# A change to a kernel

A Trainium2 kernel in raw Bass. Each change is traced through the code before it is run; then its result is given, and at the end why.

## The inputs

From the reference program:

~~~python
D_MODEL = 1024
BATCH = 1
SEQ = 512
DEPTH = 1
N_MIXERS = 4
QBLOCK = 128
NORM_EPS = 1e-6
NEG_BIG = -1e30
F32 = jnp.float32
DA_HEADS = 8
DA_HEAD_DIM = 64
DA_IN_WIDTH = 3 * DA_HEADS * 2 * DA_HEAD_DIM
NSA_HEADS = 16
NSA_KV_GROUPS = 2
NSA_HEAD_DIM = 64
NSA_QBLOCK = 64
CMP_BLOCK = 32
CMP_STRIDE = 16
CMP_HIDDEN = 256
SEL_BLOCK = 64
N_SELECT = 8
WINDOW = 512
NSA_IN_WIDTH = NSA_HEADS * NSA_HEAD_DIM + 6 * NSA_KV_GROUPS * NSA_HEAD_DIM + 3 * NSA_HEADS
GDN_HEADS = 8
GDN_HEAD_DIM = 128
GDN_CHUNK = 64
GDN_IN_WIDTH = 4 * GDN_HEADS * GDN_HEAD_DIM + 2 * GDN_HEADS
CONV_WIDTH = 4
LRU_WIDTH = D_MODEL
LRU_BLOCKS = 4
LRU_C = 8.0
N_GROUPS = 4
EXPERTS_PER_GROUP = 4
N_EXPERTS = N_GROUPS * EXPERTS_PER_GROUP
TOP_K_IN_GROUP = 2
D_EXPERT = 512
CTX_LEN = 256
GRID_W = 64
F_WIDTH = D_MODEL // 2
F_GROUPS = 4
F_GROUP_DIM = F_WIDTH // F_GROUPS
HEAD_DIM = 64
NA_WIDTH = D_MODEL - F_WIDTH
NA_HEADS = NA_WIDTH // HEAD_DIM
MIX_WIDTH = F_WIDTH + NA_WIDTH
WIN_ROWS_MAX = 8
def setup_inputs(seed=0):
    out = dict(first_inputs(seed))
    for name, value in second_inputs(seed + 1).items():
        if name != "x":
            out[name + "_2"] = value
    return out
def setup_inputs(seed=0):
    import zlib
    import numpy as np
    out = dict(_drawn_inputs(seed))
    spreads = {}
    factors = {'norm_ffn': 2.993,
     'da_q_norm': 4.668,
     'da_k_norm': 3.983,
     'da_lambda_q1': 2.874,
     'da_lambda_k2': 7.724,
     'da_subln': 3.412,
     'moe_b_group': 4.564,
     'moe_b_router': 8.0,
     'ctx_2': 2.855,
     'norm_g_2': 7.559,
     'b_ada_2': 3.702,
     'q_norm_g_2': 8.0,
     'k_norm_g_2': 8.0,
     'rel_bias_2': 40.174}
    for name, (base, spread) in spreads.items():
        noise = np.random.default_rng([zlib.crc32(name.encode()), seed]).standard_normal(out[name].shape)
        drawn = base * np.exp(spread * noise) if base else spread * noise
        out[name] = jnp.asarray(drawn.astype(out[name].dtype))
    for name, factor in factors.items():
        out[name] = (out[name] * factor).astype(out[name].dtype)
    return out
~~~

## The kernel

This version passes the check below. Parts that the changes do not touch are left out, as marked.

~~~python
from contextlib import ExitStack
import numpy as np
import concourse.bass as bass
from concourse import mybir
ALU = mybir.AluOpType
ACT = mybir.ActivationFunctionType
AX = mybir.AxisListType
F32 = mybir.dt.float32
I32 = mybir.dt.int32
U32 = mybir.dt.uint32
P = 128
SEQ, D = 512, 1024
TT = SEQ // P
KD = D // P
LAST = SEQ - P
EPS = 1e-6
HEADS, DH = 8, 64
CH = 512
QK_CHUNKS = 4
LAMBDA_INIT = 0.2
BIG = 1e30
GROUPS, PER_GROUP = 4, 4
# ... lines 23 to 33 stand in the diff
CT = CTX // P
GRID = 64
ROWS_G = SEQ // GRID
H2 = 8
W2 = 512
QC, KC = 16, 32
KEY_COL = [0, 8, 24, 32]
# ... lines 41 to 46 left out
W_IN, W_OUT, W_MOE = 0, (6, 9), 10
# ... lines 48 to 60 left out
def attention_steps(i):
    first, second = 2 * i, 2 * i + 1
    turned, rest = divmod(first - 12, HEADS)
    turned = turned if 0 <= turned < TT - 1 and rest == 0 else None
    todo = []
# ... lines 66 to 96 left out
def tail_steps(s):
    todo = []
    for name, at in (("o_raw0", 5), ("o_raw1", 9), ("o_mean", 10), ("o_norm", 11), ("x_add0", 19), ("x_add1", 23)):
        t, rest = divmod(s - at, HEADS)
        if 0 <= t < TT and rest == 0 and (name != "o_norm" or t == TT - 1):
            todo.append((name, t))
    if s == HEADS * TT + 3:
        todo.append(("ctx", 0))
    if HEADS * TT + 7 <= s < HEADS * TT + 11:
        todo.append(("cxT", s - HEADS * TT - 7))
    if s == HEADS * TT + 6:
        todo.append(("norm2_first", 0))
    if s == HEADS * TT + 8:
        todo.append(("norm2", 0))
    if HEADS * TT + 11 <= s < HEADS * TT + 15:
        todo.append(("xT2", s - HEADS * TT - 11))
    return todo
# ... lines 114 to 146 stand in the diff
SEVEN = ("q1", "k0", "k1"), ("v", "q", "u", "ng", "fg")
HALF = SEQ // 2
PRODUCTS = [("A11", "B11"), ("A12", "B21"), ("S2", "T2"), ("S1", "T1"), ("S3", "T3"), ("S4", "B22"), ("A22", "T4")]
# ... lines 150 to 169 left out
def mixer_steps(i):
    first, second = 2 * i, 2 * i + 1
    c = i // 2 - 1 if i >= 2 and i % 2 == 0 else None
    todo = []
# ... lines 174 to 194 left out
def build(nc, ctx, A, out):
    def sb(name, shape, dt=F32):
        return ctx.enter_context(nc.sbuf_tensor(name, shape, dt))
    def sem(name):
        return ctx.enter_context(nc.semaphore(name))
# ... lines 200 to 202 left out
    buf_c = sb("buf_c", [P, 4096])
    buf_d = sb("buf_d", [P, 4096])
    ring = sb("ring", [P, SLOTS, 4096])
    s_buf = sb("s_buf", [P, 2, 2, 512])
# ... lines 207 to 211 left out
    ones = sb("ones", [P, P])
# ... lines 213 to 237 left out
    r_a = sb("r_a", [P, TT, EXPERTS])
    r_b = sb("r_b", [P, TT, 4])
    r_c = sb("r_c", [P, TT, 4])
# ... lines 241 to 247 stand in the diff
    full_tiles = sb("full_tiles", [P, 4, EXPERTS])
    weight = sb("weight", [P, 2, TT])
    row_f = sb("row_f", [P, 2, TT])
    iota16 = sb("iota16", [P, 16])
    prio = sb("prio", [P, 4])
    row_i = sb("row_i", [P, 2, TT], I32)
    tok_i = sb("tok_i", [P, TT], I32)
    spill_i = sb("spill_i", [P, SPILL + 1], I32)
    place_f = sb("place_f", [P, 2, TT])
# ... lines 257 to 269 left out
    zeros = s_buf[:, 1, 1, P:2 * P]
# ... lines 271 to 273 left out
    slots_iota = s_buf[:, 1, 0, 0:P]
    sub_from = s_buf[:, 1, 0, P:P + SUB_SETS]
# ... lines 276 to 282 stand in the diff
    xs = buf_a[:, :].rearrange("p (t d) -> p t d", t=TT)
    v = xs
# ... lines 285 to 296 left out
    hid = buf_c[:, 3072:4096].rearrange("p (b f) -> p b f", b=2)
# ... lines 298 to 340 left out
    full = {c: [sem(f"{c}_full{i}") for i in range(2)] for c in ("sc", "tp", "mm")}
    free = {c: [sem(f"{c}_free{i}") for i in range(2)] for c in ("sc", "tp", "mm")}
    bufs = {"sc": SC, "tp": TP, "mm": MM}
    turn = {}
    count = {"sc": 0, "tp": 0, "mm": 0}
    def book(c, *key):
        turn[(c, *key)] = count[c]
        count[c] += 1
# ... lines 349 to 355 left out
        if place in ADA_ROWS_BEHIND:
# ... lines 357 to 396 left out
    for name, m in moe_steps():
        if name in ("gate", "up"):
            book("mm", name, m)
        elif name == "hid":
# ... lines 401 to 406 stand in the diff
        book("sc", "last", t)
    for i, item in enumerate(PROJ2):
# ... lines 409 to 413 left out
                book("tp", "x3T", 2 * x3_tile_in(*item) + b)
        book("mm", *item)
        if i >= 1 and PROJ2[i - 1] in QK2:
            book("tp", "qkT2", QK2.index(PROJ2[i - 1]))
# ... lines 418 to 446 left out
    def buf(c, n):
        return bufs[c][n % 2]
# ... lines 449 to 461 left out
    def claim(eng, c, n, more=0):
        if n >= 2:
            eng.wait_ge(free[c][n % 2], more + n // 2)
    def filled(eng, c, n, more=0):
        eng.wait_ge(full[c][n % 2], more + (n // 2 + 1))
    def drained(eng, c, n, more=0):
        eng.wait_ge(free[c][n % 2], more + (n // 2 + 1))
    def fill(ins, c, n):
        ins.then_inc(full[c][n % 2], 1)
    def drain(ins, c, n):
        ins.then_inc(free[c][n % 2], 1)
# ... lines 473 to 493 left out
    xs2_ready = sem("xs2_ready")
    w_rt_ready = sem("w_rt_ready")
# ... lines 496 to 501 stand in the diff
    x_first = [sem(f"x_first{j}") for j in range(4)]
    iota_ready = sem("iota_ready")
    pick_ready = sem("pick_ready")
    xg_ready = [sem(f"xg_ready{b}") for b in range(2)]
    y_stored = [sem(f"y_stored{b}") for b in range(2)]
# ... lines 507 to 513 left out
    spill_ready = sem("spill_ready")
# ... lines 515 to 548 left out
    def spill_count(eng):
        eng.wait_ge(spill_ready, 1)
# ... lines 551 to 553 left out
    def _(sp):
        def load(i, src, k=KD):
            dst = ring[:, i % SLOTS, :].rearrange("p (k n) -> p k n", k=k)
            sp.dma_start(dst, src).then_inc(w_landed[i % SLOTS], 16)
# ... lines 558 to 585 left out
        with nc.allow_non_contiguous_dma(reason="small vectors laid along partitions"):
# ... lines 587 to 593 left out
            sp.dma_start(b_rt[:, GROUPS:20], A["moe_b_router"].broadcast_to([P, EXPERTS])).then_inc(late_loaded, 16)
# ... lines 595 to 599 left out
        load(W_IN + 5, w_in[:, :, 5 * CH:6 * CH])
# ... lines 601 to 607 left out
        for c in range(2):
            load(W_OUT[c], w_out[:, :, c * CH:(c + 1) * CH])
        def matrix(m, e):
            name = ("moe_w_gate", "moe_w_up", "moe_w_down")[m]
# ... lines 612 to 618 stand in the diff
                filled(sp, "mm", turn["mm", ("gate", "up")[m], n])
        filled(sp, "tp", turn["tp", "ada_rows", ADA_CHUNKS - 1])
# ... lines 621 to 627 stand in the diff
                filled(sp, "sc", turn["sc", "scores", TT * HEADS - 1])
                for t in range(CT):
                    sp.dma_start(cx[:, t, :], A["ctx_2"][0, t * P:(t + 1) * P, :]).then_inc(ctx_loaded[t], 16)
# ... lines 631 to 641 left out
                filled(sp, "sc", turn["sc", "cv"])
            elif i in (2, 5):
# ... lines 644 to 650 stand in the diff
                with sp.If(spills > o):
                    e = sp.value_load(spill_i[0:1, bass.ds(o, 1)], min_val=0, max_val=EXPERTS - 1)
                    for m, (k, dst) in enumerate(((KD, ring[:, 1, :]), (KD, ring[:, 2, :]), (FC, ring[:, 1, :]))):
# ... lines 654 to 657 left out
                        sp.dma_start(dst.rearrange("p (k n) -> p k n", k=k), matrix(m, e)).then_inc(spill_w, 16)
        def load2(name, src, k=KD, n=512):
            i, _ = slot_of[name]
            sp.dma_start(ring[:, i, 0:k * n].rearrange("p (k n) -> p k n", k=k), src).then_inc(w_landed[i], 16)
# ... lines 662 to 671 stand in the diff
                else:
                    sp.wait_ge(product_done[1], 7 * (c - 3))
            load2(name, w_in2[:, :, PARTS[name] * W2:(PARTS[name] + 1) * W2])
            if name == "f_in":
                filled(sp, "sc", turn["sc", "down", SETS - 1])
# ... lines 677 to 711 left out
    def _(pe):
        mm, transpose = nc.tensor.matmul, nc.tensor.transpose
# ... lines 714 to 754 left out
        def seven_products(f, j):
            what = SEVEN[f][j]
            w = w_half(what)
            for step, (left, right) in enumerate(PRODUCTS, 1):
                before, b_step = divmod(7 * j + step - 1 - 6, 7)
                if before >= 0 and b_step == 0:
                    pe.wait_ge(p1_copied[f], before + 1)
                elif before >= 0:
                    pe.wait_ge(sum_done[f], 7 * before + SUMS_BEHIND[b_step])
# ... lines 764 to 793 left out
        for i in (0, 1, 2, 3, 16, 17):
# ... lines 795 to 818 left out
            if i == 2:
                pe.wait_ge(diag_ready, 1)
                mm(bank(0, 0, 6), ones[:], part["c11"], start=True, stop=True).then_inc(rstd_row_ready, 1)
            work_behind("unit", i)
        for s in range(ATTENTION_STEPS):
            for name, m in attention_steps(s):
# ... lines 825 to 836 left out
                elif name == "scores":
# ... lines 838 to 844 left out
                    for c in range(2):
                        rows = slice(c * DH, (c + 1) * DH)
# ... lines 847 to 934 left out
        for c in range(2):
            n = turn["mm", "g_x", c]
            claim(pe, "mm", n)
            fill(mm(buf("mm", n), ones[:], o_sb[:, c * 512:(c + 1) * 512], start=True, stop=True), "mm", n)
        cv_products(0, 4)
        n = turn["mm", "places"]
        claim(pe, "mm", n)
        pe.wait_ge(sel_ready, 1)
        pe.wait_ge(pool_consts, 3)
        for i in range(TT + 1):
            last = mm(buf("mm", n)[:, 0:(TT + 1) * 16], tri[:] if i == 0 else ones[:],
                      sel_pad[:, TT - i:2 * TT + 1 - i, :], start=(i == 0), stop=(i == TT))
        fill(last, "mm", n)
        cv_products(4, 8)
        n = turn["mm", "ids"]
# ... lines 950 to 956 stand in the diff
        def gate_or_up(m, s):
            n = turn["mm", ("gate", "up")[m], s]
            claim(pe, "mm", n)
            pe.wait_ge(x_ready, s + 1)
            tiles = [moe_tile(s, j) for j in range(4)]
            x_part = xsT[:, s % 4, :].rearrange("p (j k n) -> p j k n", j=4, k=KD)
            for q, r in (tiles[0], tiles[3]):
                landed(moe_load(q, m, r))
            for k in range(KD):
                for j, (q, r) in enumerate(tiles):
                    rows = slice(SUB * j, SUB * (j + 1))
                    last = mm(buf("mm", n)[rows, :], x_part[:, j, k, :], slot(moe_load(q, m, r))[:, k, :],
                              start=(k == 0), stop=(k == KD - 1))
            fill(last, "mm", n)
        def hid_transposes(s):
            drained(pe, "mm", turn["mm", "up", s])
# ... lines 973 to 975 left out
        def down(s):
            n = turn["sc", "down", s]
            claim(pe, "sc", n)
            drained(pe, "tp", turn["tp", "hid", s])
            tiles = [moe_tile(s, j) for j in range(4)]
            for q, r in (tiles[0], tiles[3]):
                landed(moe_load(q, 2, r))
            for m in range(2):
                for f in range(FC):
                    for j, (q, r) in enumerate(tiles):
                        rows = slice(SUB * j, SUB * (j + 1))
                        last = mm(buf("sc", n)[rows, m, :], hidT[:, s % 3, f * P + SUB * j:f * P + SUB * (j + 1)],
                                  slot(moe_load(q, 2, r), FC)[:, f, m * CH:(m + 1) * CH],
                                  start=(f == 0), stop=(f == FC - 1))
            fill(last, "sc", n)
        for name, s in moe_steps():
            if name == "gate":
                gate_or_up(0, s)
            elif name == "up":
                gate_or_up(1, s)
            elif name == "hid":
# ... lines 997 to 1002 stand in the diff
                for i in range(2 * TT):
                    c, t = i % 2, i // 2
                    pe.wait_ge(last_ready, i + 1)
                    last = mm(buf("mm", n)[:, t * P:(t + 1) * P], slot_pick[:, c * TT + t, :], ident[:],
                              start=(c == 0), stop=(c == 1))
                fill(last, "mm", n)
        spills = spill_count(pe)
        with pe.If(spills > 0):
            for s in (SETS - 2, SETS - 1):
                drained(pe, "tp", turn["tp", "hid", s])
                drained(pe, "sc", turn["sc", "down", s])
# ... lines 1014 to 1050 left out
        def last_rows(t):
            n = turn["sc", "last", t]
            claim(pe, "sc", n)
            if t == 0:
                drained(pe, "mm", turn["mm", "last_T"])
                drained(pe, "sc", turn["sc", "down", SETS - 1])
# ... lines 1057 to 1125 left out
        for s in range(MIXER_STEPS):
            for name, m in mixer_steps(s):
                c, g = divmod(m, 4)
                if name == "scores":
# ... lines 1130 to 1133 left out
                    for hh in range(2):
                        rows = slice(hh * DH, (hh + 1) * DH)
# ... lines 1136 to 1219 left out
    def _(act):
        S = nc.scalar
# ... lines 1222 to 1373 left out
        def y_copy(s):
# ... lines 1375 to 1379 left out
            if s >= 2:
                act.wait_ge(y_stored[s % 2], 16 * (s // 2))
            drain(S.copy(y_sb[:, s % 2, :].rearrange("p (m n) -> p m n", m=2), buf("sc", n)), "sc", n)
            drained(act, "sc", n)
            act.dma_start(y_d[s * P:(s + 1) * P, :], y_sb[:, s % 2, :]).then_inc(y_stored[s % 2], 16)
        for name, s in moe_steps():
            if name == "gate":
                n = turn["mm", "gate", s]
                filled(act, "mm", n)
                if s >= PASSES:
                    drained(act, "mm", turn["mm", "up", s - PASSES])
                ins = S.activation(sg[:, s % 3, :], buf("mm", n), ACT.Silu)
                drain(ins, "mm", n)
            elif name == "hid":
                n = turn["tp", "hid", s]
                filled(act, "tp", n)
                drain(S.copy(hidT[:, s % 3, :], buf("tp", n)), "tp", n)
            elif name == "down":
                y_copy(s)
            elif name == "last_T":
                n = turn["mm", "last_T"]
                filled(act, "mm", n)
# ... lines 1402 to 1408 stand in the diff
                with act.If(spills > o):
                    act.wait_ge(spill_pe, 4 * o + 3)
# ... lines 1411 to 1417 left out
                    act.dma_start(y_d[bass.ds(o * P + SETS * P, P), :], y_sb[:, 0, :]).then_inc(spill_y, 16)
# ... lines 1419 to 1474 left out
        def silu(n, dst, src):
            th, ch = Q_BLOCKS[n]
            rows = dst[:, 2 * ch:2 * ch + 2, th * HALF:(th + 1) * HALF]
            S.activation(rows, src.rearrange("p (f n) -> p f n", f=2), ACT.Silu).then_inc(gate_done, 1)
# ... lines 1479 to 1541 left out
    def _(dve):
        V = nc.vector
        links = [0]
        def link(ins):
            links[0] += 1
            ins.then_inc(dve_done, 1)
            dve.wait_ge(dve_done, links[0])
# ... lines 1549 to 1563 left out
        def ada_out(c):
# ... lines 1565 to 1574 left out
            if c < 4:
                dst = (mod_sh if c < 2 else mod_g)[:, :, cols]
                ins = V.tensor_tensor(dst, turned[:, :, 0:2].rearrange("p k b -> p b k"),
                                      added.unsqueeze(1).to_broadcast([P, 2, 4]), ALU.add)
            else:
                ins = V.tensor_tensor(gate_col[:, cols], turned[:, :, 0], added, ALU.add)
# ... lines 1581 to 1585 left out
        def first_lambda():
            dve.wait_ge(late_loaded, 10 * 16)
            link(V.tensor_tensor(lam_pr[:], lam_in[:, 0:2, :], lam_in[:, 2:4, :], ALU.mult))
            V.tensor_reduce(lam[:, 0:2], lam_pr[:], AX.X, ALU.add).then_inc(lam_sum, 1)
# ... lines 1590 to 1656 left out
        def scale_rows(t):
            filled(dve, "mm", turn["mm", "proj", t])
            dve.wait_ge(rstd_row_ready, 1)
            rows = hT[:, :, t * P:(t + 1) * P]
# ... lines 1661 to 1690 left out
        for j in range(3):
            at = 4 * j + 4
# ... lines 1693 to 1726 left out
        V.scalar_tensor_tensor(out=mod_g[:], in0=mod_g[:], scalar=1.0, in1=norm_g[:].unsqueeze(1).to_broadcast([P, 2, KD]),
                               op0=ALU.add, op1=ALU.mult).then_inc(mod_ready, 1)
# ... lines 1729 to 1736 left out
        V.tensor_tensor(w_rt[:], w_rt[:], gain2[:].unsqueeze(2).to_broadcast([P, KD, 20]), ALU.mult).then_inc(w_rt_ready, 1)
# ... lines 1738 to 1752 left out
        for s in range(ATTENTION_STEPS):
            for name, m in attention_steps(s):
# ... lines 1755 to 1763 left out
                        last = V.tensor_tensor_reduce(out=s_buf[:, b, c, 0:w], in0=buf("sc", n)[:, c, 0:w],
                                                      in1=dist[:, 512 - w:512], scale=-2.0 ** -(h + 1), scalar=3.0e38,
                                                      op0=ALU.add, op1=ALU.min, accum_out=nmx[:, b, c:c + 1])
                    drain(last, "sc", n)
                elif name == "pd":
# ... lines 1769 to 1775 left out
                    V.scalar_tensor_tensor(out=pd[:, b, 0:w], in0=s_buf[:, b, 1, 0:w], scalar=ratio[:, b, 1:2],
                                           in1=s_buf[:, b, 0, 0:w], op0=ALU.mult, op1=ALU.add).then_inc(pd_ready, 1)
# ... lines 1778 to 1801 left out
                    drain(V.tensor_tensor(xt, xt, buf("mm", n), ALU.add), "mm", n)
# ... lines 1803 to 1811 left out
                elif name == "norm2":
# ... lines 1813 to 1815 left out
                    V.tensor_tensor(gate_diag, ident[:].unsqueeze(1).to_broadcast([P, KD, P]),
                                    gate_col[:].unsqueeze(2).to_broadcast([P, KD, P]), ALU.mult).then_inc(gate_ready, 1)
# ... lines 1818 to 1820 left out
                    drain(V.tensor_copy(xT2[:, 2 * m + 1, 0:LAST], buf("tp", n)[:, 0:LAST]), "tp", n)
# ... lines 1822 to 1824 left out
        drain(V.tensor_copy(xT2[:, 4:8, LAST:SEQ], buf("tp", n).rearrange("p (k n) -> p k n", k=4)), "tp", n)
# ... lines 1826 to 1829 left out
        drain(V.tensor_tensor(logit[:], buf("mm", n)[:, 0:TT * 20].rearrange("p (t e) -> p t e", t=TT),
                              b_rt[:].unsqueeze(1).to_broadcast([P, TT, 20]), ALU.add), "mm", n)
# ... lines 1832 to 1840 left out
        V.tensor_tensor(g_exp[:], groups, wide(r_m[:, 0, :], GROUPS), ALU.subtract).then_inc(ge_in, 1)
# ... lines 1842 to 1847 left out
        V.tensor_tensor(in_group[:], in_group[:], wide(r_m[:, 1, :], PER_GROUP), ALU.subtract).then_inc(ge_in, 1)
# ... lines 1849 to 1851 left out
        link(V.scalar_tensor_tensor(out=in_group[:], in0=e_pick[:, 0], scalar=-4.0, in1=in_group[:],
                                    op0=ALU.mult, op1=ALU.add))
        link(V.tensor_reduce(r_m[:, 2, :], in_group[:], AX.X, ALU.max))
        first_of_max(e_pick[:, 1], in_group[:], r_m[:, 2, :])
        for c in range(2):
            last = V.tensor_tensor(picks[:, c].rearrange("p t (g e) -> p t g e", g=GROUPS),
                                   g_pick[:].unsqueeze(3).to_broadcast([P, TT, GROUPS, PER_GROUP]),
                                   e_pick[:, c].unsqueeze(2).to_broadcast([P, TT, GROUPS, PER_GROUP]), ALU.mult)
        link(last)
        V.tensor_tensor(sel[:], picks[:, 0], picks[:, 1], ALU.add).then_inc(sel_ready, 1)
        link(V.tensor_reduce(r_m[:, 3, :], g_exp[:], AX.X, ALU.add))
# ... lines 1863 to 1868 left out
        filled(dve, "mm", n)
        drain(V.tensor_copy(place, buf("mm", n)[:, 0:(TT + 1) * 16].rearrange("p (t e) -> p t e", e=16)), "mm", n)
# ... lines 1871 to 1877 stand in the diff
        dve.wait_ge(iota_ready, 1)
# ... lines 1879 to 1886 stand in the diff
            V.tensor_scalar(slot_pick[:, i, :].rearrange("p (q n) -> p q n", q=4),
                            slots_iota[:, 0:SUB].unsqueeze(1).to_broadcast([P, 4, SUB]), slot_f[:, i:i + 1],
# ... lines 1889 to 1923 stand in the diff
                c, t = i % 2, i // 2
                j = c * TT + t
                V.tensor_scalar(slot_pick[:, j, :], slots_iota, slot_f[:, j:j + 1], weight[:, c, t:t + 1],
                                ALU.is_equal, ALU.mult).then_inc(last_ready, 1)
        def x_turn(s):
            if s == 0:
                for j in range(4):
# ... lines 1931 to 1934 left out
                    last = V.tensor_tensor(part, part, gain2[:].unsqueeze(2).to_broadcast([P, KD, SUB]), ALU.mult)
# ... lines 1936 to 1939 left out
            if s >= 4:
                filled(dve, "mm", turn["mm", "up", s - 4])
# ... lines 1942 to 1944 left out
            V.tensor_tensor(part, part, gain2[:].unsqueeze(1).unsqueeze(3).to_broadcast([P, 4, KD, SUB]),
                            ALU.mult).then_inc(x_ready, 1)
        def by_row(ap):
            return ap.rearrange("p (q k) -> p q k", k=FC)
        for name, s in moe_steps():
            if name == "x":
# ... lines 1951 to 1956 stand in the diff
                n = turn["mm", "up", s]
                drained(dve, "mm", turn["mm", "gate", s])
                filled(dve, "mm", n)
                if s >= 2:
                    filled(dve, "tp", turn["tp", "hid", s - 2])
                drain(V.tensor_tensor(hid[:, s % 2, :].rearrange("p (k q) -> p q k", k=FC), by_row(sg[:, s % 3, :]),
                                      by_row(buf("mm", n)), ALU.mult), "mm", n)
        spills = spill_count(dve)
        with dve.If(spills > 0):
            with dve.Fori(0, SPILL) as o:
# ... lines 1967 to 1988 left out
            drain(V.tensor_tensor(xt, xt, buf("sc", n), ALU.add), "sc", n)
# ... lines 1990 to 2002 left out
                last = V.tensor_scalar(x3T[:, k, t * P:(t + 1) * P], buf("tp", n)[:, (k - 4) * P:(k - 3) * P],
                                       mod_g[:, 0, k:k + 1], mod_sh[:, 0, k:k + 1], ALU.mult, ALU.add)
# ... lines 2005 to 2105 left out
        V.tensor_tensor(u[:, 2:4, 0:256], two(part["c11"]), two(part["c21"]), ALU.subtract).then_inc(u_ready, 1)
# ... lines 2107 to 2117 left out
        def mirrored(m, n):
# ... lines 2119 to 2128 left out
            drain(V.tensor_tensor(y[:, :, 257:512:2], odd[:, :, ::-1], sin_odd[:, :, ::-1], ALU.subtract), "sc", n)
# ... lines 2130 to 2132 left out
            drain(V.tensor_tensor(xt, xt, buf("sc", n), ALU.add), "sc", n)
            drained(dve, "sc", n)
        def add_out(n, t, a):
# ... lines 2136 to 2140 left out
            ins = V.tensor_tensor(xt, xt, buf("sc", n)[:, a, :], ALU.add)
# ... lines 2142 to 2146 left out
        for s in range(MIXER_STEPS):
            for name, m in mixer_steps(s):
# ... lines 2149 to 2153 left out
                    link(V.tensor_reduce(den[:, m % 2, :], buf("sc", n)[:, :, 256:512], AX.X, ALU.min))
# ... lines 2155 to 2165 left out
                    drain(V.tensor_tensor(mixT[:, 2 * (m - 4):2 * (m - 4) + 2, :], buf("sc", n),
                                          fgT[:, 2 * (m - 4):2 * (m - 4) + 2, :], ALU.mult), "sc", n)
# ... lines 2168 to 2177 left out
                elif name == "gate":
# ... lines 2179 to 2184 left out
                    drain(V.tensor_tensor(scaled, back(buf("tp", n)), grid(ngT[:, :, :]), ALU.mult), "tp", n)
                    drained(dve, "tp", n)
                    filled(dve, "mm", n_o)
                    ins = V.tensor_tensor(grid(mixT[:, 4:8, :]), back(buf("mm", n_o)), scaled, ALU.mult)
# ... lines 2189 to 2194 left out
    def _(pool):
        G = nc.gpsimd
        links = [0]
        def link(ins):
            links[0] += 1
            ins.then_inc(pool_done, 1)
            pool.wait_ge(pool_done, links[0])
        link(G.memset(half[:], -0.5))
        link(G.memset(ones[:], 1.0))
        G.affine_select(out=ident[:], in_=ones[:], compare_op=ALU.is_equal, fill=0.0, base=0,
                        pattern=[[1, P]], channel_multiplier=-1).then_inc(pool_consts, 1)
# ... lines 2206 to 2208 left out
        def power(dst, src, width, signal):
            G.tensor_tensor(dst, src, half[:, 0:width], ALU.pow).then_inc(signal, 1)
# ... lines 2211 to 2214 left out
        G.memset(o_sb[:, 0:KD * 32], 0.0)
        link(G.iota(dist, pattern=[[1, 512]], base=P - 512, channel_multiplier=-1,
                    allow_small_or_imprecise_dtypes=True))
        G.affine_select(out=dist, in_=dist, compare_op=ALU.is_ge, fill=-BIG, base=512 - P,
                        pattern=[[-1, 512]], channel_multiplier=1).then_inc(pool_consts, 1)
        G.affine_select(out=tri[:], in_=ones[:], compare_op=ALU.is_gt, fill=0.0, base=0,
# ... lines 2221 to 2227 stand in the diff
        G.iota(tok_i[:], pattern=[[P, TT]], base=0, channel_multiplier=1).then_inc(pool_consts, 1)
        pool.wait_ge(pool_consts, 3)
        pool.dma_start(ids_d.rearrange("(p c) a -> p (c a)", p=P), zeros[:, 0:ROWS // P].bitcast(I32)).then_inc(ids_zeroed, 16)
# ... lines 2231 to 2240 left out
        pool.dma_start(y_d[(SETS - 1) * P:ROWS, :].rearrange("(p s) n -> p s n", p=P),
                       ring[:, 2, 0:D].unsqueeze(1).to_broadcast([P, SPILL + 1, D])).then_inc(y_zeroed, 16)
# ... lines 2243 to 2253 left out
        for t_last, tiles in ((TT - 2, range(TT - 1)), (TT - 1, [TT - 1])):
            norm2_power(t_last)
            if t_last == TT - 2:
                G.iota(sub_from, pattern=[[SUB, SUB_SETS]], base=0, channel_multiplier=0,
                       allow_small_or_imprecise_dtypes=True)
                G.iota(slots_iota, pattern=[[-1, P]], base=0, channel_multiplier=0,
                       allow_small_or_imprecise_dtypes=True).then_inc(iota_ready, 1)
            for t in tiles:
# ... lines 2262 to 2265 left out
        for s in range(SETS):
            if s >= 2:
# ... lines 2268 to 2273 stand in the diff
                                        ).then_inc(xg_ready[s % 2] if s > 0 else x_first[j], 16)
        pool.wait_ge(rows_ready, 1)
        pool.wait_ge(ids_zeroed, 16)
        spills = spill_count(pool)
        with pool.If(spills > 0):
            for c in range(2):
                for t in range(TT):
                    pool.indirect_dma_start(out=ids_d, out_offset=bass.IndirectOffsetOnAxis(ap=row_i[:, c, t:t + 1], axis=0),
                                            in_=tok_i[:, t:t + 1], in_offset=None).then_inc(ids_stored, 16)
            pool.wait_ge(ids_stored, 8 * 16)
        for o in range(SPILL):
            with pool.If(spills > o):
                pool.wait_ge(spill_pe, 4 * o + 1)
                pool.dma_start(idx[:, SUB_SETS:SUB_SETS + 1], ids_d[(SETS + o) * P:(SETS + o + 1) * P, :]).then_inc(spill_idx, 16)
                pool.wait_ge(spill_idx, 16 * (o + 1))
                pool.indirect_dma_start(out=xg[:, 0, :], out_offset=None, in_=xn_d,
                                        in_offset=bass.IndirectOffsetOnAxis(ap=idx[:, SUB_SETS:SUB_SETS + 1], axis=0)
# ... lines 2291 to 2298 stand in the diff
            for c in range(2):
                i = 2 * t + c
                pool.indirect_dma_start(out=yg[i % 4], out_offset=None, in_=y_d,
                                        in_offset=bass.IndirectOffsetOnAxis(ap=row_i[:, c, t:t + 1], axis=0)
# ... lines 2303 to 2318 left out
        def bias_table(i):
            shift = (16, 8, 0)[i]
            G.tensor_tensor(bias[i].rearrange("p (h r n) -> p r h n", h=H2, r=ROWS_G),
                            mask[:, i, :].unsqueeze(1).unsqueeze(1).to_broadcast([P, ROWS_G, H2, KC]),
                            rel[:, :, :, shift:shift + KC], ALU.subtract).then_inc(bias_ready, 1)
        for j in range(CT, len(QK2)):
            qk_power(j)
            if j == len(QK2) - 1:
# ... lines 2327 to 2337 left out
                G.tensor_copy(dft[:, :, 1, ODD:256], dft_in[:, 1, :, 1:FREQ:2]).then_inc(dft_ready, 1)
# ... lines 2339 to 2343 left out
        for a in range(2):
# ... lines 2345 to 2347 left out
            for k in range(KD):
                w = ring[:, i, k * CH:(k + 1) * CH]
                G.tensor_tensor(w, w, g_x[:, a * CH:(a + 1) * CH], ALU.mult).then_inc(w_out_gated, 1)
# ... lines 2351 to 2354 left out
def _shape_constants():
# ... lines 2356 to 2363 left out
    for tile in (0, 1, 3):
        q = tile * QC + QC - 1 - np.arange(P) % QC
        first = np.clip(q - QC // 2, 0, GRID - QC)[:, None]
        key = KEY_COL[tile] + np.arange(KC)[None, :]
# ... lines 2368 to 2390 left out
~~~

## The check

Each version is built for the chip and then run in the instruction-level simulator with its race detector on. The run must end, and the outputs must be finite and agree with the reference within bounds. A version can fail by a data race, a semaphore race, a deadlock, NaN or inf, wrong values, a read of memory that it has not written, or a refusal by the build. The simulator fills memory that was never written with NaN and refuses most reads of bytes that still belong to an earlier tile. The race detector takes semaphore waits and drains, with what follows from them, as order. Queue order serves between TensorE's matmuls and transposes, except in the row-tile case below; on another engine it does not order a compute instruction's write after an earlier compute instruction's read, whatever the distance. It also counts as data races, when nothing orders them, two engines on one PSUM bank and 32-partition quadrant, reads included; two matmuls from different row tiles of one tiling mode into one bank and quadrant; and two Pool instructions in which different Q7 cores both read or both write the same 16 partitions, the cores being counted from each operand's start partition. A wait on an engine's compute instruction covers its earlier compute instructions. Most reads of SBUF or PSUM bytes last written under another tensor's name are refused, padding included.

## Change 1, to the kernel above

~~~diff
--- before.py
+++ after.py
@@ -23,11 +23,13 @@
 EXPERTS = GROUPS * PER_GROUP
 F = 512
 FC = F // P
-CAP, SUB = 96, 32
+CAP, SMALL, SUB = 96, 64, 32
 PASSES = 3
-QUADS = EXPERTS // 4
-SETS = QUADS * PASSES
-SPILL = 10
+TRIOS = 4
+SETS = PASSES + 2 * TRIOS
+FIXED, FREE = 4, 12
+WIDE = 2 * TRIOS
+SPILL = 12
 ROWS = (SETS + SPILL) * P
 TO_SUB = 1.5 * SUB * 2.0 ** 23
 CTX = 256
@@ -114,33 +116,37 @@
 TAIL_OT = [HEADS * TT + 5, HEADS * TT + 6]
 ATTENTION_STEPS = HEADS * TT // 2 + 8
 def moe_steps():
-    todo = [("x", 0)]
-    for q in range(QUADS):
-        a, b, c = (PASSES * q + p for p in range(PASSES))
-        if q == 0:
-            todo += [("gate", a), ("up", a), ("gate", b), ("gate", c), ("picks", 0)]
-        else:
-            todo += [("gate", a), ("x", c), ("gate", b), ("gate", c), ("up", a)]
-        todo += [("up", b), ("hid", a), ("up", c)]
-        todo += [("hid", b), ("down", a)]
-        if q == 0:
-            todo.append(("last_T", 0))
-        todo += [("hid", c), ("down", b)]
-        if q < QUADS - 1:
-            todo.append(("x", c + 1))
-        todo.append(("down", c))
-        if q < QUADS - 1:
-            todo.append(("x", c + 2))
+    a, b, c = range(PASSES)
+    todo = [("x", a), ("rows", 0), ("gate", a), ("up", a), ("ids2", 0), ("gate", b), ("gate", c), ("picks", 0),
+            ("up", b), ("hid", a), ("up", c), ("hid", b), ("down", a), ("last_T", 0), ("hid", c), ("down", b),
+            ("x", c + 1), ("down", c), ("x", c + 2)]
+    for r in range(TRIOS):
+        a, b = PASSES + 2 * r, PASSES + 2 * r + 1
+        todo += [("gate", a), ("gate", b)]
+        if r < TRIOS - 1:
+            todo.append(("x", a + 2))
+        todo += [("up", a), ("up", b), ("hid", a), ("down", a)]
+        if r < TRIOS - 1:
+            todo.append(("x", b + 2))
+        todo += [("hid", b), ("down", b)]
     return todo
 def x_set_in(m, s):
     return s + 1 if m == 0 and s < PASSES - 1 else None
 SUB_SETS = 4 * SETS
+FIXED_SUBS = 4 * PASSES
+FREE_SUBS = SUB_SETS - FIXED_SUBS
 def moe_tile(s, j):
-    q, p = divmod(s, PASSES)
-    return q, (4 * p + j) // PASSES
+    if s < PASSES:
+        return 0, (4 * s + j) // PASSES
+    r, second = divmod(s - PASSES, 2)
+    return 1 + r, (1 + j // 2) if second else j // 3
+def last_set_of(q, r):
+    return min(r, PASSES - 1) if q == 0 else PASSES + 2 * (q - 1) + min(r, 1)
 FIRST_LOADS = [(0, 0), (1, 0), (0, 1), (0, 2), (0, 3), (1, 1)]
 def moe_load(q, m, r):
-    return W_MOE + (FIRST_LOADS.index((m, r)) if (q, m, r) < (1, 0, 0) and (m, r) in FIRST_LOADS else 12 * q + 4 * m + r)
+    if q == 0:
+        return W_MOE + (FIRST_LOADS.index((m, r)) if (m, r) in FIRST_LOADS else 4 * m + r)
+    return W_MOE + 12 + 9 * (q - 1) + 3 * m + r
 PROJ2 = ([("ck", t) for t in range(CT)]
          + [("k", t) for t in range(TT)])
 QK2 = PROJ2 + [("q", n) for n in range(4)]
@@ -241,7 +247,9 @@
     r_m = sb("r_m", [P, 6, TT])
     picks = sb("picks", [P, 2, TT, EXPERTS])
     sel_pad = sb("sel_pad", [P, 2 * TT + 1, EXPERTS])
-    row_96 = sb("row_96", [P, EXPERTS])
+    row_from = sb("row_from", [P, EXPERTS])
+    cap = sb("cap", [P, EXPERTS])
+    row_at = sb("row_at", [P, FREE])
     quarter = sb("quarter", [P, 1])
     set_f = sb("set_f", [P, 2 * TT])
     slot_f = sb("slot_f", [P, 2 * TT])
@@ -276,7 +284,12 @@
     idx = o_sb[:, 512:512 + SUB_SETS + 1].bitcast(I32)
     place = s_buf[:, 0, 0, 384:384 + (TT + 1) * EXPERTS].rearrange("p (t e) -> p t e", e=EXPERTS)
     r_d = s_buf[:, 0, 0, 256:384].rearrange("p (c t e) -> p c t e", c=2, t=TT)
-    sub_pick = s_buf[:, 1, 1, 0:2 * TT * SUB_SETS].rearrange("p (i s) -> p i s", i=2 * TT)
+    sub_pick = s_buf[:, 1, 1, 0:2 * TT * FIXED_SUBS].rearrange("p (i s) -> p i s", i=2 * TT)
+    sub_pick2 = s_buf[:, 1, 1, 2 * TT * FIXED_SUBS:2 * TT * SUB_SETS].rearrange("p (i s) -> p i s", i=2 * TT)
+    narrow_from = r_c[:, 0, 0:1]
+    expert_at = s_buf[:, 0, 1, 192:192 + FREE].bitcast(I32)
+    at_place = s_buf[:, 0, 0, 0:FREE * FREE].rearrange("p (e q) -> p e q", e=FREE)
+    at_place_by = s_buf[:, 0, 1, 32:32 + FREE * FREE].rearrange("p (e q) -> p e q", e=FREE)
     slot_pick = pd[:, :, :].rearrange("p a (b n) -> p (a b) n", n=P)
     lam_in = buf_d[:, 2048:2048 + 4 * DH].rearrange("p (n d) -> p n d", n=4)
     lam_pr = buf_d[:, 2304:2304 + 2 * DH].rearrange("p (n d) -> p n d", n=2)
@@ -401,6 +414,8 @@
             book("tp", "hid", m)
         elif name == "down":
             book("sc", "down", m)
+        elif name == "ids2":
+            book("tp", "ids2")
         elif name == "last_T":
             book("mm", "last_T")
     for t in range(TT):
@@ -496,6 +511,8 @@
     ge_in, ge_out = sem("ge_in"), sem("ge_out")
     sel_ready = sem("sel_ready")
     rows_ready = sem("rows_ready")
+    experts_known = sem("experts_known")
+    subs_ready = sem("subs_ready")
     y_zeroed = sem("y_zeroed")
     xn_stored, ids_zeroed, ids_stored = sem("xn_stored"), sem("ids_zeroed"), sem("ids_stored")
     x_turned, x_ready, xq_stored = sem("x_turned"), sem("x_ready"), sem("xq_stored")
@@ -612,7 +629,7 @@
             src = A[name][0, e] if isinstance(e, int) else A[name][0, bass.ds(e, 1)].rearrange("a r n -> (a r) n")
             return src.rearrange("(p k) n -> p k n", p=P)
         def used(q, m, r):
-            n = PASSES * q + min(r, PASSES - 1)
+            n = last_set_of(q, r)
             if m == 2:
                 filled(sp, "sc", turn["sc", "down", n])
             else:
@@ -621,7 +638,13 @@
         sp.dma_start(ring[:, 1, :].rearrange("p (k n) -> p k n", k=KD),
                      A["w_in_2"][0].rearrange("(k p) n -> p k n", p=P)[:, :, PARTS["v"] * W2:(PARTS["v"] + 1) * W2]
                      ).then_inc(cv_w_landed, 16)
-        order = sorted(((q, m, r) for q in range(QUADS) for m in range(3) for r in range(4)), key=lambda e: moe_load(*e))
+        order = sorted([(0, m, r) for m in range(3) for r in range(FIXED)]
+                       + [(1 + q, m, r) for q in range(TRIOS) for m in range(3) for r in range(3)], key=lambda e: moe_load(*e))
+        def expert(q, r):
+            if q == 0:
+                return r
+            place = 2 * (q - 1) + r if r < 2 else WIDE + q - 1
+            return sp.value_load(expert_at[0:1, place:place + 1], min_val=FIXED, max_val=EXPERTS - 1)
         for i in [0, 1, 4, 2, 5, 3, *range(SLOTS, len(order))]:
             q, m, r = order[i]
             if i == 2:
@@ -644,7 +667,9 @@
                 filled(sp, "mm", turn["mm", "w_out", 2 * TT - (2 if i == 2 else 1)])
             else:
                 used(*order[i - SLOTS])
-            load(moe_load(q, m, r), matrix(m, 4 * q + r), FC if m == 2 else KD)
+            if (q, m, r) == (1, 0, 0):
+                sp.wait_ge(experts_known, 1)
+            load(moe_load(q, m, r), matrix(m, expert(q, r)), FC if m == 2 else KD)
         spills = spill_count(sp)
         with sp.If(spills > 0):
             with sp.Fori(0, SPILL) as o:
@@ -662,10 +687,7 @@
         w_in2 = A["w_in_2"][0].rearrange("(k p) n -> p k n", p=P)
         for c, name in enumerate(("k", "v", "q", "f_in", "na_gate", "f_gate")):
             if c < 3:
-                if c < 2:
-                    filled(sp, "mm", turn["mm", "up", SETS - 1])
-                else:
-                    filled(sp, "sc", turn["sc", "down", SETS - 3])
+                filled(sp, "mm", turn["mm", "up", SETS - (2 if c == 0 else 1)])
             else:
                 if c == 3:
                     filled(sp, "mm", turn["mm", "k", TT - 1])
@@ -950,7 +972,7 @@
         claim(pe, "mm", n)
         for i in range(2 * TT):
             pe.wait_ge(pick_ready, i + 1)
-            last = mm(buf("mm", n)[:, 0:SUB_SETS], slot_pick[:, i, :], sub_pick[:, i, :],
+            last = mm(buf("mm", n)[:, 0:FIXED_SUBS], slot_pick[:, i, :], sub_pick[:, i, :],
                       start=(i == 0), stop=(i == 2 * TT - 1))
         fill(last, "mm", n)
         cv_products(8, CT * KD)
@@ -997,6 +1019,14 @@
                 hid_transposes(s)
             elif name == "down":
                 down(s)
+            elif name == "ids2":
+                n = turn["tp", "ids2"]
+                claim(pe, "tp", n)
+                pe.wait_ge(subs_ready, 1)
+                for i in range(2 * TT):
+                    last = mm(buf("tp", n)[:, 0:FREE_SUBS], slot_pick[:, i, :], sub_pick2[:, i, :],
+                              start=(i == 0), stop=(i == 2 * TT - 1))
+                fill(last, "tp", n)
             elif name == "last_T":
                 n = turn["mm", "last_T"]
                 claim(pe, "mm", n)
@@ -1402,7 +1432,7 @@
                 drain(S.copy(last_pick, buf("mm", n)), "mm", n)
         spills = spill_count(act)
         with act.If(spills > 0):
-            act.wait_ge(y_stored[0], 16 * SETS // 2)
+            act.wait_ge(y_stored[0], 16 * (SETS // 2))
             act.sem_inc(spill_y, 16)
             act.sem_inc(spill_act, 1)
             with act.Fori(0, SPILL) as o:
@@ -1871,7 +1901,7 @@
         drained(dve, "mm", n)
         link(V.tensor_scalar(r_a[:], place[:, 0:TT, :], float(CAP), float(2 * ROWS), ALU.is_ge, ALU.mult))
         link(V.tensor_tensor(r_a[:], r_a[:], place[:, 0:TT, :], ALU.add))
-        link(V.tensor_tensor(r_a[:], r_a[:], row_96[:].unsqueeze(1).to_broadcast([P, TT, EXPERTS]), ALU.add))
+        link(V.tensor_tensor(r_a[:], r_a[:], row_from[:].unsqueeze(1).to_broadcast([P, TT, EXPERTS]), ALU.add))
         link(V.tensor_tensor(r_d, picks[:], r_a[:].unsqueeze(1).to_broadcast([P, 2, TT, EXPERTS]), ALU.mult))
         link(V.tensor_reduce(place_f[:], r_d, AX.X, ALU.add))
         at_row = place_f[:].rearrange("p c t -> p (c t)")
@@ -1879,8 +1909,8 @@
         link(V.tensor_scalar(set_f[:], at_row, 0.5 - SUB / 2, TO_SUB, ALU.add, ALU.add))
         link(V.scalar_tensor_tensor(out=slot_f[:], in0=set_f[:], scalar=TO_SUB, in1=at_row,
                                     op0=ALU.subtract, op1=ALU.subtract))
-        V.scalar_tensor_tensor(out=sub_pick, in0=set_f[:].unsqueeze(2).to_broadcast([P, 2 * TT, SUB_SETS]), scalar=TO_SUB,
-                               in1=sub_from[:].unsqueeze(1).to_broadcast([P, 2 * TT, SUB_SETS]),
+        V.scalar_tensor_tensor(out=sub_pick, in0=set_f[:].unsqueeze(2).to_broadcast([P, 2 * TT, FIXED_SUBS]), scalar=TO_SUB,
+                               in1=sub_from[:, 0:FIXED_SUBS].unsqueeze(1).to_broadcast([P, 2 * TT, FIXED_SUBS]),
                                op0=ALU.subtract, op1=ALU.is_equal)
         for i in range(2 * TT):
             c, t = divmod(i, TT)
@@ -1889,35 +1919,76 @@
                             tok_f[:, t:t + 1], ALU.is_equal, ALU.mult).then_inc(pick_ready, 1)
         n = turn["mm", "ids"]
         filled(dve, "mm", n)
-        drain(V.tensor_scalar(idx[:, 0:SUB_SETS], buf("mm", n)[:, 0:SUB_SETS], 4.0, quarter[:], ALU.mult, ALU.add),
+        drain(V.tensor_scalar(idx[:, 0:FIXED_SUBS], buf("mm", n)[:, 0:FIXED_SUBS], 4.0, quarter[:], ALU.mult, ALU.add),
               "mm", n)
         length = place[:, TT, :]
-        tiles, upto = full_tiles[:, 0, :], full_tiles[:, 1, :]
-        link(V.tensor_scalar(tiles, length, float(CAP), None, ALU.is_gt))
-        for q in (1, 2, 3):
-            link(V.scalar_tensor_tensor(out=tiles, in0=length, scalar=float(CAP + q * P), in1=tiles,
-                                        op0=ALU.is_gt, op1=ALU.add))
-        link(V.tensor_tensor_scan(upto, ones[:, 0:16], tiles, 0.0, ALU.mult, ALU.add))
-        before = s_buf[:, 0, 0, 0:SPILL * EXPERTS].rearrange("p (o e) -> p o e", o=SPILL)
-        spill_f = s_buf[:, 0, 1, 0:SPILL + 1]
-        link(V.tensor_tensor(before, upto.unsqueeze(1).to_broadcast([P, SPILL, EXPERTS]),
-                             iota16[:, 0:SPILL].unsqueeze(2).to_broadcast([P, SPILL, EXPERTS]), ALU.is_le))
-        V.tensor_reduce(spill_f[:, 0:SPILL], before, AX.X, ALU.add)
-        link(V.tensor_copy(spill_f[:, SPILL:SPILL + 1], upto[:, EXPERTS - 1:EXPERTS]))
-        link(V.tensor_scalar(spill_f, spill_f, float(EXPERTS - 1), None, ALU.min))
-        V.tensor_copy(spill_i[:], spill_f).then_inc(spill_ready, 1)
-        spill_base, step_back = full_tiles[:, 2, :], full_tiles[:, 3, :]
-        link(V.tensor_tensor(spill_base, upto, tiles, ALU.subtract))
-        link(V.tensor_scalar(spill_base, spill_base, float(P), float(SETS * P - CAP), ALU.mult, ALU.add))
-        link(V.tensor_tensor(step_back, row_96[:], spill_base, ALU.subtract))
-        link(V.tensor_scalar(r_a[:], place[:, 0:TT, :], float(CAP), None, ALU.is_lt))
-        link(V.tensor_tensor(r_a[:], r_a[:], step_back.unsqueeze(1).to_broadcast([P, TT, EXPERTS]), ALU.mult))
-        link(V.tensor_tensor(r_a[:], r_a[:], spill_base.unsqueeze(1).to_broadcast([P, TT, EXPERTS]), ALU.add))
-        link(V.tensor_tensor(r_a[:], r_a[:], place[:, 0:TT, :], ALU.add))
-        for c in range(2):
-            link(V.tensor_tensor(picks[:, c], picks[:, c], r_a[:], ALU.mult))
-            link(V.tensor_reduce(row_f[:, c, :], picks[:, c], AX.X, ALU.add))
-        V.tensor_copy(row_i[:], row_f[:]).then_inc(rows_ready, 1)
+        few, few_upto, shift, at = (full_tiles[:, i, 0:FREE] for i in range(4))
+        link(V.tensor_scalar(few, length[:, FIXED:EXPERTS], float(SMALL), None, ALU.is_le))
+        link(V.tensor_tensor_scan(few_upto, ones[:, 0:FREE], few, 0.0, ALU.mult, ALU.add))
+        link(V.tensor_scalar(narrow_from, few_upto[:, FREE - 1:FREE], -1.0, float(FREE - 1), ALU.mult, ALU.add))
+        link(V.scalar_tensor_tensor(out=shift, in0=few_upto, scalar=2.0, in1=iota16[:, 0:FREE],
+                                    op0=ALU.mult, op1=ALU.subtract))
+        link(V.scalar_tensor_tensor(out=shift, in0=shift, scalar=narrow_from, in1=few, op0=ALU.add, op1=ALU.mult))
+        link(V.tensor_tensor(at, iota16[:, 0:FREE], few_upto, ALU.subtract))
+        link(V.tensor_tensor(at, at, shift, ALU.add))
+        link(V.tensor_tensor(at_place, at.unsqueeze(2).to_broadcast([P, FREE, FREE]),
+                             iota16[:, 0:FREE].unsqueeze(1).to_broadcast([P, FREE, FREE]), ALU.is_equal))
+        link(V.tensor_tensor(at_place_by, at_place, iota16[:, FIXED:EXPERTS].unsqueeze(2).to_broadcast([P, FREE, FREE]),
+                             ALU.mult))
+        link(V.tensor_reduce(shift, at_place_by.rearrange("p e q -> p q e"), AX.X, ALU.add))
+        V.tensor_copy(expert_at, shift).then_inc(experts_known, 1)
+        def rows_and_spills():
+            link(V.tensor_tensor(at_place_by, at_place, row_at[:].unsqueeze(1).to_broadcast([P, FREE, FREE]), ALU.mult))
+            link(V.tensor_reduce(row_from[:, FIXED:EXPERTS], at_place_by, AX.X, ALU.add))
+            link(V.tensor_scalar(cap[:, FIXED:EXPERTS], at, float(WIDE), float(CAP - SMALL), ALU.is_lt, ALU.mult))
+            link(V.tensor_scalar(cap[:, FIXED:EXPERTS], cap[:, FIXED:EXPERTS], float(SMALL), None, ALU.add))
+            wide_cap = cap[:].unsqueeze(1).to_broadcast([P, TT, EXPERTS])
+            link(V.tensor_tensor(r_a[:], place[:, 0:TT, :], wide_cap, ALU.is_ge))
+            link(V.scalar_tensor_tensor(out=r_a[:], in0=r_a[:], scalar=float(2 * ROWS), in1=place[:, 0:TT, :],
+                                        op0=ALU.mult, op1=ALU.add))
+            link(V.tensor_tensor(r_a[:], r_a[:], row_from[:].unsqueeze(1).to_broadcast([P, TT, EXPERTS]), ALU.add))
+            link(V.tensor_tensor(r_d, picks[:], r_a[:].unsqueeze(1).to_broadcast([P, 2, TT, EXPERTS]), ALU.mult))
+            link(V.tensor_reduce(place_f[:], r_d, AX.X, ALU.add))
+            link(V.tensor_scalar(set_f[:], at_row, 0.5 - SUB / 2, TO_SUB, ALU.add, ALU.add))
+            V.scalar_tensor_tensor(out=sub_pick2, in0=set_f[:].unsqueeze(2).to_broadcast([P, 2 * TT, FREE_SUBS]),
+                                   scalar=TO_SUB,
+                                   in1=sub_from[:, FIXED_SUBS:SUB_SETS].unsqueeze(1).to_broadcast([P, 2 * TT, FREE_SUBS]),
+                                   op0=ALU.subtract, op1=ALU.is_equal).then_inc(subs_ready, 1)
+            tiles, upto = full_tiles[:, 0, :], full_tiles[:, 1, :]
+            over = full_tiles[:, 2, :]
+            link(V.tensor_tensor(over, length, cap[:], ALU.subtract))
+            link(V.tensor_scalar(tiles, over, 0.0, None, ALU.is_gt))
+            for q in (1, 2, 3):
+                link(V.scalar_tensor_tensor(out=tiles, in0=over, scalar=float(q * P), in1=tiles,
+                                            op0=ALU.is_gt, op1=ALU.add))
+            link(V.tensor_tensor_scan(upto, ones[:, 0:16], tiles, 0.0, ALU.mult, ALU.add))
+            before = s_buf[:, 0, 0, 0:SPILL * EXPERTS].rearrange("p (o e) -> p o e", o=SPILL)
+            spill_f = s_buf[:, 0, 1, 0:SPILL + 1]
+            link(V.tensor_tensor(before, upto.unsqueeze(1).to_broadcast([P, SPILL, EXPERTS]),
+                                 iota16[:, 0:SPILL].unsqueeze(2).to_broadcast([P, SPILL, EXPERTS]), ALU.is_le))
+            V.tensor_reduce(spill_f[:, 0:SPILL], before, AX.X, ALU.add)
+            link(V.tensor_copy(spill_f[:, SPILL:SPILL + 1], upto[:, EXPERTS - 1:EXPERTS]))
+            link(V.tensor_scalar(spill_f, spill_f, float(EXPERTS - 1), None, ALU.min))
+            V.tensor_copy(spill_i[:], spill_f).then_inc(spill_ready, 1)
+            spill_base, step_back = full_tiles[:, 2, :], full_tiles[:, 3, :]
+            link(V.tensor_tensor(spill_base, upto, tiles, ALU.subtract))
+            link(V.scalar_tensor_tensor(out=spill_base, in0=spill_base, scalar=float(P), in1=cap[:],
+                                        op0=ALU.mult, op1=ALU.subtract))
+            link(V.tensor_scalar(spill_base, spill_base, float(SETS * P), None, ALU.add))
+            link(V.tensor_tensor(step_back, row_from[:], spill_base, ALU.subtract))
+            link(V.tensor_tensor(r_a[:], place[:, 0:TT, :], wide_cap, ALU.is_lt))
+            link(V.tensor_tensor(r_a[:], r_a[:], step_back.unsqueeze(1).to_broadcast([P, TT, EXPERTS]), ALU.mult))
+            link(V.tensor_tensor(r_a[:], r_a[:], spill_base.unsqueeze(1).to_broadcast([P, TT, EXPERTS]), ALU.add))
+            link(V.tensor_tensor(r_a[:], r_a[:], place[:, 0:TT, :], ALU.add))
+            for c in range(2):
+                link(V.tensor_tensor(picks[:, c], picks[:, c], r_a[:], ALU.mult))
+                link(V.tensor_reduce(row_f[:, c, :], picks[:, c], AX.X, ALU.add))
+            V.tensor_copy(row_i[:], row_f[:]).then_inc(rows_ready, 1)
+        def ids_of_free():
+            n = turn["tp", "ids2"]
+            filled(dve, "tp", n)
+            drain(V.tensor_scalar(idx[:, FIXED_SUBS:SUB_SETS], buf("tp", n)[:, 0:FREE_SUBS], 4.0, quarter[:],
+                                  ALU.mult, ALU.add), "tp", n)
         def last_picks():
             link(V.tensor_scalar(slot_f[:], at_row, -1.0, float((SETS - 1) * P), ALU.mult, ALU.add))
             for i in range(2 * TT):
@@ -1951,6 +2022,10 @@
                 x_turn(s)
             elif name == "gate" and x_set_in(0, s) is not None:
                 x_turn(x_set_in(0, s))
+            elif name == "rows":
+                rows_and_spills()
+            elif name == "ids2":
+                ids_of_free()
             elif name == "picks":
                 last_picks()
             elif name == "up":
@@ -2221,7 +2296,14 @@
                         pattern=[[1, P]], channel_multiplier=-1)
         G.iota(iota16[:], pattern=[[1, 16]], base=0, channel_multiplier=0, allow_small_or_imprecise_dtypes=True)
         G.iota(prio[:], pattern=[[-1, 4]], base=4, channel_multiplier=0, allow_small_or_imprecise_dtypes=True)
-        G.iota(row_96[:], pattern=[[CAP, EXPERTS]], base=0, channel_multiplier=0, allow_small_or_imprecise_dtypes=True)
+        G.iota(row_from[:, 0:FIXED], pattern=[[CAP, FIXED]], base=0, channel_multiplier=0,
+               allow_small_or_imprecise_dtypes=True)
+        G.memset(row_from[:, FIXED:EXPERTS], float(2 * ROWS))
+        G.memset(cap[:], float(CAP))
+        G.iota(row_at[:, 0:WIDE], pattern=[[2 * P, TRIOS], [CAP, 2]], base=PASSES * P, channel_multiplier=0,
+               allow_small_or_imprecise_dtypes=True)
+        G.iota(row_at[:, WIDE:FREE], pattern=[[2 * P, TRIOS]], base=PASSES * P + 2 * CAP, channel_multiplier=0,
+               allow_small_or_imprecise_dtypes=True)
         link(G.memset(zeros[:], 0.0))
         G.memset(sel_pad[:], 0.0)
         G.iota(tok_f[:], pattern=[[P, TT]], base=0, channel_multiplier=1, allow_small_or_imprecise_dtypes=True)
@@ -2268,6 +2350,8 @@
                 pool.wait_ge(x_turned, s - 1)
             if s == 0:
                 pool.wait_ge(xq_stored, 4 * TT * 16)
+            elif s == PASSES:
+                drained(pool, "tp", turn["tp", "ids2"])
             for j in range(4):
                 pool.indirect_dma_start(out=xg[:, s % 2, j * 256:(j + 1) * 256], out_offset=None, in_=xn_quarters,
                                         in_offset=bass.IndirectOffsetOnAxis(ap=idx[:, 4 * s + j:4 * s + j + 1], axis=0)
@@ -2291,8 +2375,10 @@
                                         ).then_inc(spill_x, 16)
                 pool.wait_ge(spill_y, 16 * (o + 2))
         pool.wait_ge(y_zeroed, 16)
-        pool.wait_ge(y_stored[0], 16 * SETS // 2)
-        pool.wait_ge(y_stored[1], 16 * (SETS // 2 - 1))
+        for parity in range(2):
+            pool.wait_ge(y_stored[parity], 16 * (SETS // 2))
+        drained(pool, "mm", turn["mm", "up", SETS - 1])
+        filled(pool, "tp", turn["tp", "hid", SETS - 1])
         def gather_rows(t):
             if t >= 2:
                 pool.wait_ge(yg_used, t - 1)
~~~

### Trace

1. Hunks in order.
- Constants: `SETS` 12 to 3+8=11, `SPILL` 10 to 12, `ROWS` 2816 to 23*128=2944; `FIXED`=4, `FREE`=12, `WIDE`=8.
- `moe_steps`, `moe_tile`, `last_set_of`, `moe_load`: one quad, then four trios of two sets.
- Tiles: `row_96` becomes `row_from`; `cap` and `row_at` are new.
- Views: `sub_pick` shrinks to 96 columns, `sub_pick2` takes 96:352, and `narrow_from`, `expert_at`, `at_place`, `at_place_by` are new.
- Booking: one `tp` turn `ids2`. Semaphores `experts_known`, `subs_ready`.
- SP: new order, experts by `value_load`, new waits for k, v, q.
- PE: `ids` 12 wide, `ids2` 32 wide. ACT: `y_stored` wait becomes 80.
- DVE: place assignment, `rows_and_spills`, `ids_of_free`.
- Pool: constants, an `ids2` wait at gather 3, final waits.

2. Set geometry. Trio r owns rows 384+256r to 384+256r+255, holding 96+96+64. `row_at[0:8]` is 384, 480, 640, 736 and so on; `row_at[8:12]` is 576, 832, 1088, 1344. `moe_tile`: set 3 gives experts 0,0,0,1; set 4 gives 1,1,2,2. Sub-blocks 0-2, 3-5, 6-7 agree. For the quad, set 1 gives 1,1,2,2 and set 2 gives 2,3,3,3. Waiting for `tiles[0]` and `tiles[3]` covers every expert used.

3. Is `at` a permutation? `few_upto` is an inclusive count. For a few-expert, at = i - u + (2u - i + 11 - F) = u + 11 - F, from 12-F to 11. For another, at = i - u, its index among the others, 0 to 11-F. All twelve values appear once, so `expert_at` is within 4..15, inside `min_val=FIXED, max_val=EXPERTS - 1`. `at_place_by` read as "p q e" sums the expert number for each place; later the plain order sums `row_at` for each expert. Both are the wanted axis.

4. `slot_f` is not recomputed in the second pass. Does `slot_pick` still fit the free rows? In the first pass free experts start at 2*ROWS=5888=184*32, with overflow another 5888. In the second, `row_at` is a multiple of 32. The position inside a 32-row block is place mod 32 both times. `set_f` blocks of 184 or more match none of `sub_from[:, 0:12]`, so the first product holds only fixed experts. Overflowing rows start at block 184 or above, past 43, and match nothing.

5. Overlaps in `s_buf[:, 0, 0]`: `at_place` 0:144, `before` 0:192, `r_d` 256:384, `place` 384:464. `before` overwrites `at_place` only after its last reader, the first link of `rows_and_spills`. In `[0,1]`: `spill_f` 0:13, `at_place_by` 32:176, `expert_at` 192:204; disjoint. In `[1,1]`: 0:96 and 96:352 are disjoint, so PE may still read `sub_pick`. In `full_tiles`, `over` replaces `shift`, which the unlinked `V.tensor_copy(expert_at, shift)` reads. A link of a later instruction comes between, and a wait on an engine's compute instruction covers its earlier compute instructions. `step_back` replaces `at` after the linked `cap` lines. The views of `last_pick` and the earlier use of `r_c` stand in left-out lines and cannot be checked against `expert_at` and `narrow_from`.

6. `cap` and `row_from` come from Pool before `link(G.memset(zeros...))`, where `row_96` stood and before `tok_i`'s `pool_consts`. All those operands start at partition 0, so no two Q7 cores share partitions. DVE's wait itself is not printed, but `row_from` is written at the very spot of `row_96`, which DVE read. All sixteen columns of `cap` are set.

7. PE `ids2`: claims its `tp` turn, then waits `subs_ready` 1, posted by the `sub_pick2` writer; `slot_pick` was written earlier on DVE. One accumulation group with `start=(i == 0)` in one bank, 32 columns; the Trainium skill says the first matmul must clear the bits, and it does. DVE order is x0, rows, gate 0 (x1), up 0, ids2, gate 1 (x2). PE order is gate 0, up 0, ids2, gate 1. Nothing DVE needs stands behind a PE step that needs DVE later. `last_picks` rewrites `slot_pick` after `filled(dve, "tp", n)` of ids2. Booking precedes all `hid` turns, as in issue order.

8. Pool gather 3 reads `idx` columns 12 to 15. `drained(pool, "tp", turn["tp", "ids2"])` closes that, and later gathers follow in Pool order. Gathers 0 to 2 read other columns than the new write.

9. x counts: x0; gates 0 and 1 bring x1, x2; the list brings 3, 4; trios bring 5,6, 7,8, 9,10. Eleven in increasing order, so `x_ready` at `s + 1` is right. `x_turn(5)` comes after gates 3 and 4 and waits for up 1; x6 waits for up 2. No cycle. `sg[s % 3]`: gate 3 waits up 0. `hid[s % 2]`: up 4 waits hid 2. `hidT[s % 3]`: ACT's hid 3 follows y_copy(0), which awaits down 0's fill.

10. SP loads: 12+36=48, as before. The printed order puts six in the first group, so six slots. Index 12 waits `used(0,1,2)`, up of set 2; then `experts_known`, which DVE posts before any moe step. Index 15 awaits down 1, 17 down 2, 18 gate 3, 21 up 3; each precedes its user on PE. Every `value_load` of free experts comes after index 12's wait. Their register use is not shown by the printed lines.

11. Do k, v, q overwrite weights still read? The last trio's ups are numbers 52, 53, 54, slots 4, 5, 0; downs are in 1, 2, 3. Formerly slots 4 and 5 held ups and slot 0 a down last used at `SETS - 3`, which is what the old waits say for k, v, q. Now slot 4 is up r=0, last used at SETS-2=9; slots 5 and 0 are r=1 and r=2, last used at 10. `SETS - (2 if c == 0 else 1)` fits.

12. `y_stored`: with set 10 kept on chip, each parity has five stores, 80 each. ACT's 80 and Pool's two waits of 80 can be met. If set 10 were stored, parity 0 would end at 96 and the waits would still pass, though the old counts 96 and 80 show that the last set is not stored. Where `y_copy` puts that set is left out; set 10 now has parity 0, and the spill path writes `y_sb[:, 0, :]`. Whether that touches the kept rows cannot be told from printed lines. Pool's two further waits cover the last reads of `hid` and the mm evacuation.

13. Spill arithmetic: `spill_base` = 128*(upto-tiles) - cap + 1408, so place=cap lands at the first spill row. `step_back` restores `row_from` below cap. `last_picks` uses (SETS-1)*P=1280, matching the zeroed rows of `y_d`, 13 tiles from 1280 to 2944. `ids_d` gets 23 columns. `idx` needs 45 of 512 columns.

14. Weighing: no printed line yields a fault. The riskiest new access is SP's read of `expert_at`, closed by `sp.wait_ge(experts_known, 1)`. What remains is unseen: aliases of `s_buf[0,1]`, the last set's copy, and registers for 36 loads. The forecast is a pass.

Verdict before the run: it passes the check (chance of passing: 73 in 100).

### Result

The version passed the check. It also gave the right result on a Trainium2 chip.

## Why change 1 passed

A near version failed with a data race:

~~~text
RaceCondition: Single-core race (core 0)
WRITE(buf_c) without proper synchronization with prior op READ(buf_c) which is DVE instruction #575, but this WRITE is only synchronized with DVE instructions through #574. The current op is SDMA packets on SWDGE queue 0 (qPoolDynamic) engines 0,1,2,3,4,5,6,7,8,9,10,11,12,13,14,15 (#50 on engine 0).
Prior Instruction I-6564 : DVE TensorTensor wait:S[tp_full1]>=47 out=[dt.float32@buf_c_set+3072:[[4096, 128], [1, 128], [128, 4]]] in=[dt.float32@buf_c_set+512:[[4096, 128], [1, 512]], dt.float32@psum_set+3072:[[4096, 128], [1, 512]]] op=AluOpType.mult  update:S[mm_free0]++1
[cut]
~~~

From that version to this one:

~~~diff
--- before.py
+++ after.py
@@ -2378,4 +2378,6 @@
         for parity in range(2):
             pool.wait_ge(y_stored[parity], 16 * (SETS // 2))
+        drained(pool, "mm", turn["mm", "up", SETS - 1])
+        filled(pool, "tp", turn["tp", "hid", SETS - 1])
         def gather_rows(t):
             if t >= 2:
~~~

The most fragile place is the end of the MoE phase, where a Pool DMA issued after the waits on `y_stored` writes `buf_c`. The near version's message shows the conflict: a Pool SWDGE write against DVE #575, which reads `buf_c` at offset 512 and writes at 3072. Offset 3072 is `hid[:, 0, :]`, so this is the `up` product of an even set; offset 512 fits `sg[:, 1, :]` if `sg`, whose view is not printed, starts `buf_c`, which leaves sets 4 and 10. The wait that mended it is on set 10, the last set. The writer is likely an early `gather_rows` DMA, since the view of `yg` is not printed.

In the earlier kernel, stores were enough: `up` and `hid` of set 11 came before `down` of set 10 in the list, so the wait of 96 on `y_stored[0]` covered them. The new trio order is `up a`, `up b`, `hid a`, `down a`, `hid b`, `down b`. The last store awaited is set 9's, whose PE work waits for set 9's `up` product but not for set 10's. Set 10's product is therefore unordered, which fits "only synchronized with DVE instructions through #574".

`drained(pool, "mm", turn["mm", "up", SETS - 1])` waits on that product's own increment. `filled(pool, "tp", turn["tp", "hid", SETS - 1])` also covers PE's read of `hid`; that wait alone was not run. The rule comes from the message and the check: a write after another engine's read needs a wait that reaches that read.

The trace in hindsight. The forecast was right. Step 12 came nearest: it says the two waits "cover the last reads of `hid` and the mm evacuation", which is true. It never asks what Pool writes next, or why stores stopped implying set 10's product, and it omits the read of `sg`. Step 14 then ranked `expert_at` as riskiest, though the near run broke at a Pool write to `buf_c`.

Step 5 compares `sub_pick` and `sub_pick2` with each other but leaves out `zeros`, columns 128 to 256 of the same row, which `sub_pick2` covers. Steps 5, 6, 10 and 12 lean on left-out lines. The pass settles, for the inputs run, the doubts about aliases, the last set's copy and the register loads.

To carry over. When a change reorders the steps of a software pipeline, check each buffer reuse that relied on a wait for some other step's result: the last iteration's read may no longer come before the step that is awaited.
